# A change to a kernel

A Trainium2 kernel in raw Bass. Each change is traced through the code before it is run; then its result is given, and at the end why.

## The inputs

From the reference program:

~~~python
D_MODEL = 1024
BATCH = 1
SEQ = 128
DEPTH = 2
DEC_BATCH = 1
DEC_SEQ = 512
PAST_LEN = 128
GRID_W = 64
EPS = 1e-6
GLA_HEADS = 4
GLA_DK = 64
GLA_DV = 128
GLA_LOWRANK = 16
GLA_TAU = 16.0
GLA_CHUNK = 64
GLA_QK = GLA_HEADS * GLA_DK
GLA_V = GLA_HEADS * GLA_DV
POOL_GROUPS = 4
POOL_GROUP_DIM = 128
POOL_WINDOWS = (2, 4, 8, 16)
POOL_DIM = POOL_GROUPS * POOL_GROUP_DIM
IN0_DIM = 2 * GLA_QK + 2 * GLA_V + 2 * GLA_LOWRANK + POOL_DIM
MIX0_DIM = GLA_V + POOL_DIM
ATT_HEADS = 16
ATT_KV_HEADS = 4
ATT_HD = 64
ATT_WINDOW = 128
ATT_BLOCK = 128
ROPE_THETA = 10000.0
IN1_DIM = (ATT_HEADS + 2 * ATT_KV_HEADS) * ATT_HD
PEER_HEADS = 8
PEER_NKEYS = 128
PEER_N = PEER_NKEYS * PEER_NKEYS
PEER_QDIM = 256
PEER_HALF = PEER_QDIM // 2
PEER_TOPK = 16
PEER_TOK_BLOCK = 128
kernel_name = 'hybrid_flow_ctx_prefix_step'
~~~

The reference program's inputs, by name, type and shape:

~~~text
x_prompt: float32 [1, 128, 1024]
x_sample: float32 [1, 512, 1024]
state_l0_gla: float32 [1, 2, 4, 64, 128]
cache_l1_k: float32 [1, 128, 4, 64]
cache_l1_v: float32 [1, 128, 4, 64]
c: float32 [1, 1024]
c_ctx: float32 [1024]
l0_w_mod: float32 [1024, 6144]
l0_b_mod: float32 [6144]
l0_norm1: float32 [1024]
l0_w_in: float32 [1024, 2080]
l0_w_alpha_f: float32 [16, 256]
l0_b_alpha_f: float32 [256]
l0_w_alpha_b: float32 [16, 256]
l0_b_alpha_b: float32 [256]
l0_gla_norm: float32 [128]
l0_pool_w: float32 [4, 128, 128]
l0_pool_scale: float32 [512]
l0_w_out: float32 [1024, 1024]
l0_norm2: float32 [1024]
l0_peer_wq: float32 [1024, 2048]
l0_peer_keys: float32 [8, 2, 128, 128]
l0_peer_u: float32 [16384, 1024]
l0_peer_v: float32 [16384, 1024]
l1_w_mod: float32 [1024, 6144]
l1_b_mod: float32 [6144]
l1_norm1: float32 [1024]
l1_w_in: float32 [1024, 1536]
l1_q_norm: float32 [64]
l1_k_norm: float32 [64]
l1_sink: float32 [16]
l1_w_out: float32 [1024, 1024]
l1_norm2: float32 [1024]
l1_peer_wq: float32 [1024, 2048]
l1_peer_keys: float32 [8, 2, 128, 128]
l1_peer_u: float32 [16384, 1024]
l1_peer_v: float32 [16384, 1024]
~~~

## The kernel

This version passes the check below. Parts that the changes do not touch are left out, as marked.

~~~python
from contextlib import ExitStack
import numpy as np
import concourse.bass as bass
from concourse import mybir
F32 = mybir.dt.float32
I32 = mybir.dt.int32
U32 = mybir.dt.uint32
U8 = mybir.dt.uint8
ALU = mybir.AluOpType
ACT = mybir.ActivationFunctionType
AX = mybir.AxisListType
P = 128
D = 1024
DK = D // P
PROMPT_TILES = 1
LATENT_TILES = 4
TILES = PROMPT_TILES + LATENT_TILES
TOK = TILES * P
EPS = 1e-6
HEADS0, DKH, DV = 4, 64, 128
QK = HEADS0 * DKH
VW = HEADS0 * DV
LOWRANK = 16
POOL_WINDOWS = (2, 4, 8, 16)
IN0 = 2 * QK + 2 * VW + 2 * LOWRANK + VW
Q0, K0, V0, R0, Z0, PIN0 = 0, QK, 2 * QK, 2 * QK + VW, 2 * QK + 2 * VW, 2 * QK + 2 * VW + 2 * LOWRANK
LEVELS = 7
QH, KVH, HD = 16, 4, 64
# ... lines 29 to 33 left out
MODW = 6 * D
# ... lines 35 to 39 left out
    sums = np.zeros((2, LEVELS + 1, P, P), np.float32)
# ... lines 41 to 45 left out
        sums[0, lv] = np.where(upper, (u >= mid) & (u <= x), (u > x) & (u < mid))
        sums[1, lv] = np.where(upper, (u >= mid) & (u < x), (u >= x) & (u < mid))
# ... lines 48 to 51 left out
    sums[0, LEVELS] = u <= x
    sums[1, LEVELS] = u >= x
    masks = np.concatenate([masks[:, 0:1] + masks[:, 1:2], masks[:, 2:]], 1)
    key = np.stack([(u > x), (u < x)]).astype(np.float32)
    scale = np.float32(1 / 16)
# ... lines 57 to 62 left out
    for v, (first, last) in enumerate(((1, 1), (1, 0), (0, 0), (0, 1))):
# ... lines 64 to 73 left out
        src = np.arange(P)[:, None]
# ... lines 75 to 97 left out
    def __init__(self, nc, a, block, meeting):
        self.nc, self.a, self.block, self.meeting, self.meetings = nc, a, block, meeting, 0
        self.bg, self.fill = None, None
        self.cleared = []
    def meet(self, clear=()):
# ... lines 103 to 107 left out
        def _(act):
            act.drain().then_inc(meeting, 1)
            act.wait_ge(meeting, 4 * n)
        @self.block.vector
        def _(dve):
            dve.drain().then_inc(meeting, 1)
            dve.wait_ge(meeting, 4 * n)
        @self.block.tensor
        def _(pe):
            pe.drain().then_inc(meeting, 1)
            pe.wait_ge(meeting, 4 * n)
        @self.block.sync
        def _(sp):
            sp.drain().then_inc(meeting, 1)
            sp.wait_ge(meeting, 4 * n)
            for sem in clear:
                sp.sem_clear(sem)
        for sem in self.cleared:
            nc.release_semaphore(sem)
        self.cleared = list(clear)
class Stage:
    def __init__(self, core, tag, units=0, rate=None):
        self.core, self.tag, self.stack, self.sems = core, tag, ExitStack(), []
        self.units = units
        self.rate, self.on_pe, self.lead = rate if rate else (0.0, None, 0)
# ... lines 133 to 146 left out
    def tick(self, name, eng, unit):
        if self.core.fill and self.rate:
            self.core.fill.upto(name, eng, self.base + int(unit * self.rate))
    def sb(self, name, shape, dt=F32):
        return self.stack.enter_context(self.core.nc.sbuf_tensor(f"{self.tag}_{name}", shape, dt))
    def ps(self, name, shape):
        return self.stack.enter_context(self.core.nc.psum_tensor(f"{self.tag}_{name}", shape, F32))
    def sem(self, name):
        self.sems.append(self.core.nc.alloc_semaphore(f"{self.tag}_{name}"))
        return self.sems[-1]
class Order:
    def __init__(self, eng, sem):
        self.eng, self.sem, self.n = eng, sem, 0
# ... lines 160 to 163 left out
def broadcast_row(row):
    return row.partition_broadcast(P)
def cond_of(tiles):
    return 0 if tiles[0] < PROMPT_TILES else 1
def modulation_stage(core, layer, tag, silu, chunks, w_slots=2, rate=None, tokens_too=False):
    nc, a, env = core.nc, core.a, core.env
    CH = 512
    with Stage(core, tag, chunks, rate) as s:
# ... lines 172 to 175 left out
        part = s.sb("part", [P, 2, CH])
        pm = s.ps("pm", [P, 2, CH])
        ps = s.ps("ps", [P, 2, CH])
# ... lines 179 to 182 left out
        exp_done, dve_order, silu_done = s.sem("exp_done"), s.sem("dve_order"), s.sem("silu_done")
        mm_done, part_done, fold_mm, add_done = s.sem("mm_done"), s.sem("part_done"), s.sem("fold_mm"), s.sem("add_done")
        block = core.block
        @block.sync
        def _(sp):
# ... lines 188 to 193 left out
            bias = a[f"l{layer}_b_mod"]
# ... lines 195 to 210 left out
        def _(act):
            act.wait_ge(cond_in, 32)
            nc.scalar.activation(gate[:], cond[:], ACT.Exp, scale=-1.0).then_inc(exp_done, 1)
            for n in range(chunks):
                act.wait_ge(mm_done, n + 1)
                if n >= 2:
                    act.wait_ge(fold_mm, n - 1)
                nc.scalar.activation(part[:, n % 2, :], pm[:, n % 2, :], ACT.Copy).then_inc(part_done, 1)
                s.tick("scalar", act, n + 1)
# ... lines 220 to 259 left out
def quarter_sums(nc, out, silu, w):
    for k in range(DK):
        lo = 32 * (k % 4)
        mm = nc.tensor.matmul(out[lo:lo + 32, :], silu[:, k, :], w[:, k, :], start=(k < 4), stop=(k >= 4))
    return mm
def norm_stage(core, tag, tiles, layer, norm, which, hT, rate=None):
    nc, a, env = core.nc, core.a, core.env
    x, h, ident = env["x"], env["h"], env["ident"]
    conds = sorted({cond_of([t]) for t in tiles})
    row_of = [conds.index(cond_of([t])) for t in tiles]
    NT = len(tiles)
    base = layer * MODW + which * 3 * D
    with Stage(core, tag, NT, rate) as s:
        gain = s.sb("gain", [P, D])
        ma = s.sb("scale", [P, len(conds), D])
        mb = s.sb("shift", [P, len(conds), D])
        ss = s.sb("ss", [P, NT])
        ps = s.ps("ps", [P, 2, D])
        mod_in, sq_done, mean_done, sqrt_done = s.sem("mod_in"), s.sem("sq_done"), s.sem("mean_done"), s.sem("sqrt_done")
        dve_order, act_order, h_done, tr_done, hT_done = (s.sem("dve_order"), s.sem("act_order"), s.sem("h_done"),
                                                          s.sem("tr_done"), s.sem("hT_done"))
        block = core.block
        @block.sync
        def _(sp):
            sp.dma_start(gain[:], broadcast_row(norm)).then_inc(mod_in, 16)
            if tag == "p0_pnorm":
                env["early"].wait_rows(sp, 1, 2)
            for i, c in enumerate(conds):
                sp.dma_start(ma[:, i, :], broadcast_row(env["mods"][c, base + D:base + 2 * D])).then_inc(mod_in, 16)
                sp.dma_start(mb[:, i, :], broadcast_row(env["mods"][c, base:base + D])).then_inc(mod_in, 16)
# ... lines 290 to 319 left out
        def _(pe):
            for i, t in enumerate(tiles):
                pe.wait_ge(h_done, i + 1)
                if i >= 2:
                    pe.wait_ge(hT_done, i - 1)
                for k in range(DK):
                    mm = nc.tensor.transpose(ps[:, i % 2, k * P:(k + 1) * P], h[:, t, k * P:(k + 1) * P], ident[:])
                mm.then_inc(tr_done, 1)
                s.tick("tensor", pe, i + 1)
def projection_stage(core, tag, NT, hT, w_dram, n_out, chunk, out, rate=None):
    nc = core.nc
    n_chunks = n_out // chunk
    rows = out if isinstance(out, list) else [out[:, t, :] for t in range(NT)]
    with Stage(core, tag, n_chunks * NT, rate) as s:
        w = s.sb("w", [P, 2, DK, chunk])
        ps = s.ps("ps", [P, 4, 512])
        w_in = [s.sem(f"w_in{i}") for i in range(2)]
        mm_done, out_done = s.sem("mm_done"), s.sem("out_done")
        block = core.block
        @block.sync
        def _(sp):
            for n in range(n_chunks):
                if n >= 2:
                    sp.wait_ge(mm_done, (n - 1) * NT)
                sp.dma_start(w[:, n % 2].rearrange("p k n -> p (k n)"), w_dram[n]).then_inc(w_in[n % 2], 16)
# ... lines 345 to 358 left out
        def _(act):
            for n in range(n_chunks):
                for t in range(NT):
                    i = n * NT + t
                    act.wait_ge(mm_done, i + 1)
                    nc.scalar.activation(rows[t][:, n * chunk:(n + 1) * chunk], ps[:, i % 4, 0:chunk],
                                         ACT.Copy).then_inc(out_done, 1)
                    s.tick("scalar", act, i + 1)
        @block.vector
        def _(dve):
            for i in range(n_chunks * NT):
                if s.rate:
                    dve.wait_ge(mm_done, i + 1)
                s.tick("vector", dve, i + 1)
def output_stage(core, tag, tiles, layer, rows, w_dram, rate=None, w_slots=4, rT=None):
    nc, env = core.nc, core.env
    x, ident = env["x"], env["ident"]
    conds = sorted({cond_of([t]) for t in tiles})
    NT = len(tiles)
    CHUNKS, CH = 4, D // 4
    base = layer * MODW + 2 * D
    with Stage(core, tag, 2 * NT, rate) as s:
# ... lines 381 to 385 left out
        w_in = [s.sem(f"w_in{i}") for i in range(w_slots)]
        g_in, tr_done, rT_done = s.sem("g_in"), s.sem("tr_done"), s.sem("rT_done")
        chunk_done, gated, added = s.sem("chunk_done"), s.sem("gated"), s.sem("added")
        block = core.block
        @block.sync
        def _(sp):
            for n in range(CHUNKS):
                if n >= w_slots:
                    sp.wait_ge(chunk_done, n - w_slots + 1)
                sp.dma_start(w[:, n % w_slots].rearrange("p k n -> p (k n)"), w_dram[n]).then_inc(w_in[n % w_slots], 16)
                if n == 0 and tag == "p0_out":
                    env["early"].wait_rows(sp, 0)
                if n == 0:
                    for i, c in enumerate(conds):
                        sp.dma_start(g[:, i, :], broadcast_row(env["mods"][c, base:base + D])).then_inc(g_in, 16)
        @block.tensor
        def _(pe):
            def turn(t):
# ... lines 404 to 407 left out
                mm.then_inc(tr_done, 1)
            turn(0)
            for t in range(NT):
# ... lines 411 to 415 left out
                for n in range(CHUNKS):
                    if t == 0:
                        pe.wait_ge(w_in[n % w_slots], n // w_slots * 16 + 16)
# ... lines 419 to 425 left out
        def _(act):
            for t in range(NT):
                act.wait_ge(tr_done, t + 1)
                if t >= 2:
                    act.wait_ge(chunk_done, (t - 1) * CHUNKS)
                nc.scalar.activation(rT[:, t % 2], pt[:].rearrange("p (k n) -> p k n", k=DK),
                                     ACT.Copy).then_inc(rT_done, 1)
                s.tick("scalar", act, 2 * t + 1)
                s.tick("scalar", act, 2 * t + 2)
        @block.vector
        def _(dve):
            dve.wait_ge(g_in, 16 * len(conds))
            for t in range(NT):
                s.tick("vector", dve, 2 * t + 1)
                dve.wait_ge(chunk_done, (t + 1) * CHUNKS)
                old = rows[:, tiles[t], :]
                nc.vector.tensor_tensor(old, po[:, t % 2, :], g[:, conds.index(cond_of([tiles[t]])), :], ALU.mult).then_inc(gated, 1)
                dve.wait_ge(gated, t + 1)
                xt = x[:, tiles[t], :]
                nc.vector.tensor_tensor(xt, xt, old, ALU.add).then_inc(added, 1)
                s.tick("vector", dve, 2 * t + 2)
# ... lines 447 to 453 stand in the diff
        sixteenth = s.sb("sixteenth", [P, 1])
        u = s.sb("u", [P, 2 * QK])
        kx = s.sb("kx", [P, 2, QK])
        ku = s.sb("ku", [P, 2, QK])
# ... lines 458 to 464 stand in the diff
        act_order, dve_order = s.sem("act_order"), s.sem("dve_order")
        block = core.block
        @block.sync
        def _(sp):
            sp.wait_ge(wz_clear, 3)
            sp.dma_start(wz[0:LOWRANK, 0:QK], a["l0_w_alpha_f"]).then_inc(wz_in, 16)
            sp.dma_start(wz[LOWRANK:2 * LOWRANK, QK:2 * QK], a["l0_w_alpha_b"]).then_inc(wz_in, 16)
# ... lines 472 to 482 stand in the diff
                             cs[:, 0, 2 * d:2 * d + 2, :]).then_inc(st_out, 16)
            sp.wait_ge(st_out, 32)
        @block.tensor
        def _(pe):
            pe.wait_ge(wz_in, 80)
            def decays(t):
                if t:
                    pe.wait_ge(zt_done, t)
                nc.tensor.transpose(pz[0:2 * LOWRANK, 0:P], pr[:, t, Z0:Z0 + 2 * LOWRANK], env["ident"][:]).then_inc(zt_tr, 1)
                pe.wait_ge(zt_done, t + 1)
                if t:
                    pe.wait_ge(la_done, t)
                nc.tensor.matmul(pl[:], zT[:], wz[:], start=True, stop=True).then_inc(z_mm, 1)
            def states(t):
                pe.wait_ge(la_done, t + 1)
                if t:
                    pe.wait_ge(kx_done, t)
                    pe.wait_ge(eb_done, t)
# ... lines 501 to 503 left out
                mm.then_inc(k_mm, 1)
                for j in range(4):
                    mm = nc.tensor.matmul(pb[:, j:j + 1], la[:, t, j * P:(j + 1) * P], sixteenth[:], start=True, stop=True)
                mm.then_inc(b_mm, 1)
            def sums(t):
                pe.wait_ge(ku_done, t + 1)
                if t:
                    pe.wait_ge(c_done, t)
                for d in range(2):
                    for head in range(HEADS0):
                        lo = 64 * (head % 2)
# ... lines 515 to 517 left out
                mm.then_inc(c_mm, 1)
# ... lines 519 to 526 left out
        def _(act):
            order = Order(act, act_order)
            act.wait_ge(wz_clear, 3)
            def decays(t):
                act.wait_ge(zt_tr, t + 1)
                if t:
                    act.wait_ge(z_mm, t)
                nc.scalar.activation(zT[0:2 * LOWRANK, :], pz[0:2 * LOWRANK, 0:P], ACT.Copy).then_inc(zt_done, 1)
                act.wait_ge(z_mm, t + 1)
                if t:
                    act.wait_ge(la_done, t)
                order(nc.scalar.activation(u[:], pl[:], ACT.Abs))
                order(nc.scalar.activation(u[:], u[:], ACT.Exp, scale=-1.0))
                nc.scalar.activation(u[:], u[:], ACT.Ln, bias=1.0).then_inc(l_done, 1)
            decays(0)
            for t in range(NT):
                act.wait_ge(k_mm, t + 1)
                if t:
                    act.wait_ge(ku_done, t)
                nc.scalar.activation(kx[:].rearrange("p d n -> p (d n)"), pk[:], ACT.Exp).then_inc(kx_done, 1)
                act.wait_ge(b_mm, t + 1)
                nc.scalar.activation(eb[:, t, :], pb[:, 0:4], ACT.Exp).then_inc(eb_done, 1)
# ... lines 549 to 552 left out
        def _(dve):
            order = Order(dve, dve_order)
            nc.vector.memset(wz[:], 0.0).then_inc(wz_clear, 1)
            nc.vector.memset(zT[2 * LOWRANK:, :], 1.0).then_inc(wz_clear, 1)
            nc.vector.memset(sixteenth[:], 1.0 / 16).then_inc(wz_clear, 1)
            def decays(t):
                dve.wait_ge(l_done, t + 1)
                nc.vector.scalar_tensor_tensor(la[:, t, :], pl[:], 0.0, u[:], ALU.min, ALU.subtract).then_inc(la_done, 1)
            decays(0)
            for t in range(NT):
                dve.wait_ge(kx_done, t + 1)
                if t:
                    dve.wait_ge(c_mm, t)
                k_rows = pr[:, t, K0:K0 + QK].unsqueeze(1).to_broadcast([P, 2, QK])
                nc.vector.tensor_tensor(ku[:], kx[:], k_rows, ALU.mult).then_inc(ku_done, 1)
                if t + 1 < NT:
                    decays(t + 1)
# ... lines 570 to 587 stand in the diff
    HALVES = 2
    UN = len(which) * HALVES
    SUBS = 2 * UN
    SL = LEVELS + 1
    CUT = 4
    BATCH = 3
    with Stage(core, tag, 2 * SUBS, rate) as s:
        wsum = s.sb("wsum", [P, 2, SL, P])
        mask = s.sb("mask", [P, 2, 2 * BATCH, P], U8)
# ... lines 597 to 612 left out
        const_in, gn_in, tr_done, qkT_done, d_mm, e_done, qe_done, ke_done = (
            s.sem(n) for n in ("const_in", "gn_in", "tr_done", "qkT_done", "d_mm", "e_done", "qe_done", "ke_done"))
# ... lines 615 to 617 left out
        block = core.block
# ... lines 619 to 622 left out
        def _(sp):
            sp.dma_start(gn[:], broadcast_row(a["l0_gla_norm"])).then_inc(gn_in, 16)
            sp.dma_start(wsum[:], a["k_level_sums"]).then_inc(const_in, 16)
            sp.dma_start(mask[:], a["k_level_masks"]).then_inc(const_in, 16)
        @block.tensor
        def _(pe):
            def turn(n):
# ... lines 630 to 633 left out
                    mm = nc.tensor.transpose(pt[:, j, :], pr[:, t, (2 * j + half) * P:(2 * j + half + 1) * P], env["ident"][:])
                mm.then_inc(tr_done, 1)
# ... lines 636 to 645 left out
            def scores(u, b):
# ... lines 647 to 653 left out
                def level(slot, lv, s0, t0, size):
                    for hh in range(2):
                        lo = 64 * hh
# ... lines 657 to 659 left out
                if b == 0:
                    if d == 0:
                        for hh in range(2):
                            lo = 64 * hh
# ... lines 664 to 675 left out
            def values(n):
# ... lines 677 to 680 left out
                for hh in range(2):
                    head, lo = 2 * half + hh, 64 * hh
# ... lines 683 to 747 left out
        def _(dve):
            order = Order(dve, dve_order)
            def scale(u, b):
                n, d = divmod(u, 2)
                t, half = place(n)
                lo, hi = (0, CUT) if b == 0 else (CUT, LEVELS)
# ... lines 754 to 789 left out
            def rows(i):
# ... lines 791 to 823 left out
def pool_stage(core, tag, tiles, which, pr, mix, rate=None):
    nc, a = core.nc, core.a
    NT = len(tiles)
    G = len(POOL_WINDOWS)
    with Stage(core, tag, len(which), rate) as s:
# ... lines 829 to 833 left out
        py = s.ps("py", [P, 2, VW])
        const_in, d_mm, d_done, y_mm, y_done = (s.sem(n) for n in ("const_in", "d_mm", "d_done", "y_mm", "y_done"))
        block = core.block
        @block.sync
        def _(sp):
            sp.dma_start(band[:], a["k_pool"]).then_inc(const_in, 16)
            sp.dma_start(pw[:], a["l0_pool_w"].rearrange("g i o -> i g o")).then_inc(const_in, 16)
            sp.dma_start(psc[:], broadcast_row(a["l0_pool_scale"])).then_inc(const_in, 16)
        @block.tensor
        def _(pe):
            pe.wait_ge(const_in, 48)
            for i, t in enumerate(which):
                first, last = t == 0, t == NT - 1
# ... lines 847 to 866 left out
        def _(act):
            for i in range(len(which)):
                act.wait_ge(d_mm, i + 1)
                if i >= 2:
                    act.wait_ge(y_mm, i - 1)
                nc.scalar.activation(dT[:, i % 2], pd[:, i % 2], ACT.Copy).then_inc(d_done, 1)
                s.tick("scalar", act, i + 1)
        @block.vector
        def _(dve):
            dve.wait_ge(const_in, 48)
            for i, t in enumerate(which):
                dve.wait_ge(y_mm, i + 1)
                nc.vector.tensor_tensor(mix[:, tiles[t], VW:], py[:, i % 2, :], psc[:], ALU.mult).then_inc(y_done, 1)
                s.tick("vector", dve, i + 1)
def qk_stage(core, tag, tiles, which, pr, qT, kT, vc, rate=None):
    nc, a, env = core.nc, core.a, core.env
    NT = len(which)
    prompt = cond_of(tiles) == 0
# ... lines 885 to 902 left out
        block = core.block
# ... lines 904 to 1003 left out
                        mm = nc.tensor.transpose(pq[:, j, :], pr[:, which[t], j * P:(j + 1) * P], env["ident"][:])
# ... lines 1005 to 1008 left out
                    mm = nc.tensor.transpose(pk[:, j, :], kd[:, j].rearrange("p u d -> p (u d)"), env["ident"][:])
                mm.then_inc(k_tr, 1)
def attention_stage(core, tag, tiles, which, pr, qT, kT, vc, rows, rate=None):
    nc, a, env = core.nc, core.a, core.env
    NT = len(tiles)
    prompt = cond_of(tiles) == 0
# ... lines 1015 to 1025 left out
    with Stage(core, tag, UN, rate) as s:
# ... lines 1027 to 1036 left out
        const_in, s_mm, max_done, neg_done, exp_done, tr_done, pT_done, o_mm, es_done, row_done, dve_order = (
            s.sem(n) for n in ("const_in", "s_mm", "max_done", "neg_done", "exp_done", "tr_done", "pT_done", "o_mm",
                               "es_done", "row_done", "dve_order"))
        block = core.block
        @block.sync
        def _(sp):
            sp.dma_start(win[:], a["k_window"]).then_inc(const_in, 16)
            sp.dma_start(sink[:], broadcast_row(a["l1_sink"])).then_inc(const_in, 16)
            sp.wait_ge(const_in, 32)
# ... lines 1046 to 1069 left out
                    mm = nc.tensor.transpose(ptr[:, n % 2, j, :], sc[:, n % 2, j * P:(j + 1) * P], env["ident"][:])
# ... lines 1071 to 1094 left out
        def _(act):
            for n in range(UN):
                t, head = divmod(n, QH)
# ... lines 1098 to 1103 left out
                nc.scalar.activation(es[:, t % 2, head:head + 1], sink[:, head:head + 1], ACT.Exp,
                                     bias=mx[:, n % 2:n % 2 + 1]).then_inc(es_done, 1)
# ... lines 1106 to 1108 left out
        def _(dve):
            order = Order(dve, dve_order)
            dve.wait_ge(const_in, 32)
            def largest(n):
                t, head = divmod(n, QH)
# ... lines 1114 to 1150 left out
def query_stage(core, tag, NT, layer, hT, qT, keys, keys_in, rate=None, w_slots=4):
# ... lines 1152 to 1159 left out
        block = core.block
        wv = a[f"l{layer}_peer_wq"]
        @block.sync
        def _(sp):
            for n in range(HC):
                if n >= w_slots:
                    sp.wait_ge(q_mm, n - w_slots + 1)
                sp.dma_start(w[:, n % w_slots].rearrange("p k n -> p (k n)"), wv[n]).then_inc(w_in[n % w_slots], 16)
            sp.dma_start(keys[:, 0:HC * NKEYS], a[f"l{layer}_peer_keys"].rearrange("p h n -> p (h n)")).then_inc(keys_in, 16)
            sp.dma_start(keys[:, HC * NKEYS:], a["k_count"]).then_inc(keys_in, 16)
        @block.tensor
        def _(pe):
            for n in range(HC):
                pe.wait_ge(w_in[n % w_slots], n // w_slots * 16 + 16)
                if n >= 2:
                    pe.wait_ge(qT_done, n - 1)
                for k in range(DK):
                    mm = nc.tensor.matmul(pq[:, n % 2, 0:tok], w[:, n % w_slots, k, :], hT[:, k, :], start=(k == 0), stop=(k == DK - 1))
                mm.then_inc(q_mm, 1)
                s.tick("tensor", pe, n + 1)
        @block.scalar
        def _(act):
            for n in range(HC):
                act.wait_ge(q_mm, n + 1)
                nc.scalar.activation(qT[:, n, :], pq[:, n % 2, 0:tok], ACT.Copy).then_inc(qT_done, 1)
                s.tick("scalar", act, n + 1)
        @block.vector
        def _(dve):
            for n in range(HC):
                if rate:
                    dve.wait_ge(q_mm, n + 1)
                s.tick("vector", dve, n + 1)
def select_stage(core, tag, tile, at, qT, keys, keys_in, experts, gates, rate=None):
# ... lines 1193 to 1196 left out
    with Stage(core, tag, 21, rate) as s:
# ... lines 1198 to 1212 left out
        s_mm, dve_order, shifted, exp_done = (s.sem(n) for n in ("s_mm", "dve_order", "shifted", "exp_done"))
        block = core.block
        @block.tensor
        def _(pe):
            pe.wait_ge(keys_in, 32)
            for n in range(HC):
                mm = nc.tensor.matmul(pscore[:, n, :], qT[:, n, at * P:(at + 1) * P], keys[:, n * NKEYS:(n + 1) * NKEYS], start=True, stop=True)
            mm.then_inc(s_mm, 1)
            for u in range(21):
                s.tick("tensor", pe, u + 1)
        @block.scalar
        def _(act):
            for u in range(14):
                s.tick("scalar", act, u + 1)
            act.wait_ge(shifted, 1)
            nc.scalar.activation(ts[:], ts[:], ACT.Exp).then_inc(exp_done, 1)
# ... lines 1229 to 1232 left out
            def tick():
                unit[0] += 1
                s.tick("vector", dve, unit[0])
# ... lines 1236 to 1301 left out
class Experts:
# ... lines 1303 to 1306 left out
    def __init__(self, core, mem):
        nc = core.nc
        self.core, self.goal, self.limit, self.first, self.added, self.ended, self.opened = core, 0, 0, 0, 0, 0, 0
# ... lines 1310 to 1319 left out
        self.g2 = mem.sb("g2", [P, D])
        self.py = mem.stack.enter_context(nc.psum_tensor("sum_rows", [P, D], F32))
# ... lines 1322 to 1327 left out
        self.sum_done, self.order, self.zero_done = new("sum_done"), new("order"), new("zero_done")
# ... lines 1329 to 1334 left out
        core, nc = self.core, self.core.nc
        @core.block.gpsimd
        def _(pool):
            for q, (layer, t) in enumerate(self.sequence):
                pool.wait_ge(self.selected, q + 1)
                for n in range(SLOTS):
                    rnd, r = divmod(q * SLOTS + n, RING)
                    pool.wait_ge(self.used[r], rnd + 1)
                    nc.gpsimd.indirect_dma_start(self.ring[:, r, :], None, core.a[f"l{layer}_uv"],
                                                 bass.IndirectOffsetOnAxis(ap=self.experts[:, t, n:n + 1], axis=0)
                                                 ).then_inc(self.row_in[r], 16)
# ... lines 1346 to 1361 left out
    def weigh(self, act, rnd, r, layer, diagonal):
# ... lines 1363 to 1368 left out
        nc.scalar.activation(self.wt[:, r:r + 1], self.wt[:, r:r + 1], ACT.Copy, scale=gate).then_inc(self.wt_done, 1)
# ... lines 1370 to 1407 left out
    def end_tile(self, dve, q, t, last_add):
# ... lines 1409 to 1413 left out
        nc.vector.tensor_tensor(self.yv[:], self.yv[:], self.py[:], ALU.add).then_inc(self.order, 1)
        dve.wait_ge(self.order, 2 * q + 1)
        nc.vector.tensor_tensor(self.yv[:], self.yv[:], self.g2[:], ALU.mult).then_inc(self.order, 1)
        dve.wait_ge(self.order, 2 * q + 2)
        nc.vector.tensor_tensor(x, x, self.yv[:], ALU.add).then_inc(self.tile_done, 1)
    def prepare(self):
        nc, block = self.core.nc, self.core.block
        @block.vector
        def _(dve):
            nc.vector.memset(self.zero[:], 0.0).then_inc(self.zero_done, 1)
            for r in range(RING):
                dve.sem_inc(self.used[r], 1)
    def load_gate(self, layer, c):
        core, nc = self.core, self.core.nc
        core.meet()
        with Stage(core, f"g2_{layer}_{c}") as s:
            g_in = s.sem("g_in")
# ... lines 1431 to 1438 stand in the diff
        return {"vector": self.core.block.vector, "scalar": self.core.block.scalar, "tensor": self.core.block.tensor}[name]
    def allow(self, tiles):
        self.limit = tiles * SLOTS
    def turn_tile(self, dve, q):
        if self.ended < q:
            self.end_tile(dve, q - 1, self.sequence[q - 1][1], self.last_add)
            self.ended = q
        self.last_add = None
# ... lines 1447 to 1455 left out
        layer, t = self.sequence[q]
# ... lines 1457 to 1484 left out
                def _(eng):
                    self.upto(name, eng, goal)
# ... lines 1487 to 1494 left out
        before = self.owners.count("tensor")
# ... lines 1496 to 1517 left out
    def rounds(self, name, eng, first, last, layer, before, at):
        mine = [r for r in range(RING) if r not in self.on_pe]
        with eng.Fori(first, last) as i:
            def add(r):
# ... lines 1522 to 1540 left out
        before = self.owners.count("tensor")
# ... lines 1542 to 1559 left out
class Early:
    MOD_STEPS, MOD_FIRST, MOD_CH, MOD_CHUNKS = 11, 4, 512, 12
    STEPS = MOD_STEPS + 29
    CH = IN0 // 5
    def __init__(self, core, bg, tiles):
        nc = core.nc
        self.core, self.tiles, self.goal, self.on_pe = core, tiles, 0, None
        self.done = {"vector": 0, "scalar": 0, "tensor": 0}
        flat = bg.ring[:].rearrange("p r n -> p (r n)")
        size, rows = DK * self.CH, DK * P * len(tiles)
# ... lines 1570 to 1572 left out
        self.gain, self.scale, self.shift = (flat[:, at + i * D:at + (i + 1) * D] for i in range(3))
        part, silu, mod_w = at + 3 * D, at + 4 * D, DK * self.MOD_CH
        self.part = flat[:, part:part + 2 * self.MOD_CH].rearrange("p (b n) -> p b n", b=2)
# ... lines 1576 to 1578 left out
        self.ss, self.ps = bg.wt[:, 0:len(tiles)], bg.py
        new = lambda name: nc.alloc_semaphore(f"early_{name}")
        self.rows_in, self.sq_done, self.mean_done, self.sqrt_done = new("rows_in"), new("sq_done"), new("mean_done"), new("sqrt_done")
        self.order, self.h_done, self.tr_done, self.hT_done = new("order"), new("h_done"), new("tr_done"), new("hT_done")
# ... lines 1583 to 1586 left out
    def wait_rows(self, sp, *rows):
        for i in rows:
            sp.wait_ge(self.stored[i], 16)
    def mod_step(self, name, eng, n):
        nc, chunks = self.core.nc, self.MOD_CHUNKS - self.MOD_FIRST
        CH = self.MOD_CH
# ... lines 1593 to 1619 left out
    def load(self):
        core, nc, a = self.core, self.core.nc, self.core.a
        met = 4 * core.meetings
        mods, c = core.env["mods"], cond_of(self.tiles)
        @core.block.gpsimd
        def _(pool):
            pool.wait_ge(core.meeting, met)
            first, chunks, wv = self.MOD_FIRST, self.MOD_CHUNKS - self.MOD_FIRST, a["l0_w_mod"]
# ... lines 1628 to 1652 left out
    def step(self, name, eng, n):
# ... lines 1654 to 1658 left out
        tiles, NT = self.tiles, len(self.tiles)
# ... lines 1660 to 1692 left out
        else:
            if 3 <= n < 7:
# ... lines 1695 to 1699 left out
                    mm = nc.tensor.transpose(self.ps[:, k * P:(k + 1) * P], h[:, tiles[i], k * P:(k + 1) * P], self.core.env["ident"][:])
                mm.then_inc(self.tr_done, 1)
# ... lines 1702 to 1730 left out
                def _(eng):
                    self.upto(name, eng, goal)
    def finish(self):
        self.align(self.STEPS)
        core = self.core
        @core.block.tensor
        def _(pe):
            pe.wait_ge(self.out_done, 5 * len(self.tiles))
def layer0_rows(core, tag, tiles, pr, rates):
    NT = len(tiles)
# ... lines 1741 to 1744 left out
def layer0_decays(core, tag, tiles, pr, la, st, rates):
    with Stage(core, f"{tag}_wk") as u:
        wk = u.sb("wk", [P, 2, P])
        decay_stage(core, f"{tag}_decay", tiles, pr, la, st, wk, rates["decay"])
# ... lines 1749 to 1753 left out
    NT = len(tiles)
# ... lines 1755 to 1758 left out
def joined_rows(core, tag, some, some_pr, others, others_pr, rates):
    a = core.a
    tiles = some + others
    NT = len(tiles)
    with Stage(core, f"{tag}_atth") as t:
        hT = t.sb("hT", [P, DK, NT * P])
        norm_stage(core, f"{tag}_norm", tiles, 1, a["l1_norm1"], 0, hT, rates["norm"])
        rows = [some_pr[:, i, :] for i in range(len(some))] + [others_pr[:, i, :] for i in range(len(others))]
        projection_stage(core, f"{tag}_in", NT, hT, a["l1_w_in"], IN1, IN1 // 4, rows, rates["in"])
def turned_queries(pr):
    return pr[:, :, 0:QH * HD].rearrange("p t (j n) -> p t j n", j=QH // 2)
def queries(core, tag, tiles, layer, qT, keys, keys_in, rates, w_slots=4):
    a = core.a
    NT = len(tiles)
    with Stage(core, f"{tag}_h") as t:
# ... lines 1774 to 1785 stand in the diff
    bg.allow(q0 + 1)
    output_stage(core, f"{tag}_out", tiles, layer, core.env["h"], core.a[f"l{layer}_w_out"], rates["out"])
    with Stage(core, f"{tag}q") as q:
        qT, keys, keys_in = q.sb("qT", [P, 2 * PH, len(tiles) * P]), q.sb("keys", [P, 2 * PH * NKEYS + 2 * TOPK]), q.sem("keys_in")
        queries(core, tag, tiles, layer, qT, keys, keys_in, rates)
        for i, t in enumerate(tiles):
            select_stage(core, f"{tag}_select{t}", t, i, qT, keys, keys_in, bg.experts, bg.gates, rates["select" if i else "first select"])
            bg.allow(q0 + 2 + i)
def joint_experts(core, tag, tiles, layer, q0, rates, spare):
    bg, a = core.bg, core.a
# ... lines 1796 to 1799 left out
    with Stage(core, f"{tag}q") as q:
        qT, keys, keys_in = q.sb("qT", [P, 2 * PH, len(tiles) * P]), q.sb("keys", [P, 2 * PH * NKEYS + 2 * TOPK]), q.sem("keys_in")
        norm_stage(core, f"{tag}_pnorm", tiles, layer, a[f"l{layer}_norm2"], 1, hT, rates["norm"])
        query_stage(core, f"{tag}_query", len(tiles), layer, hT, qT, keys, keys_in, rates["query"])
        for i, t in enumerate(tiles):
            select_stage(core, f"{tag}_select{t}", t, i, qT, keys, keys_in, bg.experts, bg.gates, rates["select" if i else "first select"])
            bg.allow(q0 + 2 + i)
NO_ROWS = dict.fromkeys(("norm", "in", "decay", "gla", "pool", "out", "query", "select", "qk", "attend"))
PE_0, PE_2, PE_4, PE_5, PE_6, PE_8 = (places_on_pe(n) for n in (0, 2, 4, 5, 6, 8))
EARLY_RATES = {"norm": (1.0, None, 2), "in": (1.2, None, 1), "decay": (1.0, None, 1), "gla": (1.0, None, 1), "pool": (1.0, None, 1),
# ... lines 1810 to 1816 stand in the diff
LATENT_RATES = {"norm": (3.0, PE_4, 5), "in": (1.0, PE_0, 4), "qk": (1.125, PE_4, 5), "attend": (2.25, PE_5, 3), "out": (3.0, PE_0, 4),
                "query": (0.9, PE_0, 2), "first select": (2.0, PE_8, 3), "select": (2.1, PE_8, 3)}
JOINT_RATES = {"norm": (3.0, PE_4, 5), "in": (1.4, PE_0, 4), "qk": (1.125, PE_4, 5), "attend": (2.25, PE_5, 3), "out": (4.0, PE_0, 4),
               "query": (0.7, PE_0, 2), "first select": (2.0, PE_8, 3), "select": (2.1, PE_8, 3)}
def program(nc, a):
    prompt, latents = list(range(PROMPT_TILES)), list(range(PROMPT_TILES, TILES))
    first, others = latents[0], latents[1:]
    mods = nc.dram_tensor("mods", (2, 2 * MODW), F32).ap()
    with ExitStack() as outer:
        meeting = outer.enter_context(nc.semaphore("meeting"))
        core = Core(nc, a, outer.enter_context(nc.Block()), meeting)
        mem = outer.enter_context(Stage(core, "core"))
        env = core.env = {"mods": mods}
        env.update(x=mem.sb("x", [P, TILES, D]), h=mem.sb("h", [P, TILES, D]), ident=mem.sb("ident", [P, P]), fold=mem.sb("fold", [P, 2]))
        bg = Experts(core, mem)
        core.bg = bg
        bg.prepare()
        early = env["early"] = Early(core, bg, latents)
        modulation_stage(core, 0, "mod0", early.silu, early.MOD_FIRST, early.MOD_FIRST, tokens_too=True)
        with Stage(core, "s0_mix") as m:
            pr = early.pr = m.sb("pr", [P, LATENT_TILES, IN0])
            core.fill = early
            early.load()
            bg.gather_all()
            with Stage(core, "p0_mix") as p:
                p_pr, p_la = p.sb("pr", [P, PROMPT_TILES, IN0]), p.sb("la", [P, PROMPT_TILES, 2 * QK])
# ... lines 1843 to 1857 stand in the diff
            bg.load_gate(0, 1)
        other_experts(core, "s0b", latents[1:], 0, 1, REST_RATES)
        with Stage(core, "mod1_c") as m:
            modulation_stage(core, 1, "mod1", m.sb("silu", [P, DK, 32])[:], early.MOD_CHUNKS, 2, (2.5, PE_0, 3))
        with Stage(core, "s1_att") as m:
            pr = m.sb("pr", [P, LATENT_TILES, IN1])
            qT, kT, vc = turned_queries(pr), m.sb("kT", [P, KVH, LATENT_TILES + 1, P]), m.sb("vc", [P, KVH * HD])
            half = LATENT_TILES // 2
            spare = pr[:, half:, :].rearrange("p t n -> p (t n)")
# ... lines 1867 to 1894 left out
    a, env = core.a, core.env
# ... lines 1896 to 1898 left out
        def _(sp):
            sp.dma_start(a["out_prompt"].rearrange("o p d -> p (o d)"), env["x"][:, 0, :]).then_inc(stored, 16)
            sp.dma_start(a["out_sample"].rearrange("o (t p) d -> p (o t) d", p=P), env["x"][:, 1:TILES, :]).then_inc(stored, 16)
            sp.wait_ge(stored, 32)
# ... lines 1903 to 1916 left out
    for layer in range(2):
# ... lines 1918 to 1945 left out
~~~

## The check

Each version is built for the chip and then run in the instruction-level simulator with its race detector on. The run must end, and the outputs must be finite and agree with the reference within bounds. A version can fail by a data race, a semaphore race, a deadlock, NaN or inf, wrong values, a read of memory that it has not written, or a refusal by the build. The simulator fills memory that was never written with NaN and refuses most reads of bytes that still belong to an earlier tile. The race detector takes semaphore waits and drains, with what follows from them, as order. Queue order serves between TensorE's matmuls and transposes, except in the row-tile case below; on another engine it does not order a compute instruction's write after an earlier compute instruction's read, whatever the distance. It also counts as data races, when nothing orders them, two engines on one PSUM bank and 32-partition quadrant, reads included; two matmuls from different row tiles of one tiling mode into one bank and quadrant; and two Pool instructions in which different Q7 cores both read or both write the same 16 partitions, the cores being counted from each operand's start partition. A wait on an engine's compute instruction covers its earlier compute instructions. Most reads of SBUF or PSUM bytes last written under another tensor's name are refused, padding included.

## Change 1, to the kernel above

~~~diff
--- before.py
+++ after.py
@@ -447,7 +447,6 @@
 def decay_stage(core, tag, tiles, pr, la, st, wsum_key, rate=None):
     nc, a, env = core.nc, core.a, core.env
     NT = len(tiles)
-    prompt = cond_of(tiles) == 0
     with Stage(core, tag, NT, rate) as s:
         wz = s.sb("wz", [2 * LOWRANK + 1, 2 * QK])
         zT = s.sb("zT", [2 * LOWRANK + 1, P])
@@ -458,7 +457,7 @@
         eb = s.sb("eb", [P, NT, 4])
         cs = s.sb("cs", [P, NT, 4, DV])
         pl, pk, pb, pc, pz = (s.ps(n, [P, 512]) for n in ("pl", "pk", "pb", "pc", "pz"))
-        wz_clear, wz_in, st_in, st_out = s.sem("wz_clear"), s.sem("wz_in"), s.sem("st_in"), s.sem("st_out")
+        wz_clear, wz_in, st_out = s.sem("wz_clear"), s.sem("wz_in"), s.sem("st_out")
         zt_tr, zt_done, z_mm, l_done, la_done = (s.sem(n) for n in ("zt_tr", "zt_done", "z_mm", "l_done", "la_done"))
         k_mm, kx_done, ku_done, b_mm, eb_done, c_mm, c_done = (
             s.sem(n) for n in ("k_mm", "kx_done", "ku_done", "b_mm", "eb_done", "c_mm", "c_done"))
@@ -472,11 +471,6 @@
             sp.dma_start(wz[2 * LOWRANK:, 0:QK], a["l0_b_alpha_f"].unsqueeze(0)).then_inc(wz_in, 16)
             sp.dma_start(wz[2 * LOWRANK:, QK:2 * QK], a["l0_b_alpha_b"].unsqueeze(0)).then_inc(wz_in, 16)
             sp.dma_start(wsum_key[:], a["k_key_sums"]).then_inc(wz_in, 16)
-            for d, first in () if prompt else ((0, 0), (1, LATENT_TILES - 1)):
-                sp.dma_start(st[:, d, first], a["state_l0_gla"][0, d].rearrange("(hh hp) k v -> (hp k) hh v", hp=2)
-                             ).then_inc(st_in, 16)
-            if not prompt:
-                return
             sp.wait_ge(c_done, 1)
             for d in range(2):
                 sp.dma_start(a["out_state"][0, d].rearrange("(hh hp) k v -> (hp k) hh v", hp=2),
@@ -570,18 +564,158 @@
                 dve.wait_ge(c_mm, t + 1)
                 nc.vector.tensor_copy(cs[:, t].rearrange("p j v -> p (j v)"), pc[:]).then_inc(c_done, 1)
                 s.tick("vector", dve, t + 1)
-            if prompt:
-                return
+class Ahead:
+    def __init__(self, core, tiles):
+        nc, h = core.nc, core.env["h"]
+        rows = 2 * LOWRANK + 1
+        self.core = core
+        self.wz = h[0:rows, tiles[0], 0:2 * QK]
+        self.wsum_key = h[:, tiles[0], 2 * QK:2 * QK + 2 * P].rearrange("p (d n) -> p d n", d=2)
+        self.sixteenth = h[:, tiles[0], 2 * QK + 2 * P:2 * QK + 2 * P + 1]
+        self.zT = h[0:rows, tiles[1], 0:len(tiles) * P]
+        self.u = h[:, tiles[2]:tiles[3] + 1, :].rearrange("p t (b n) -> p (t b) n", b=2)
+        self.clear, self.wz_in, self.gate_in = (nc.alloc_semaphore(f"ahead_{n}") for n in ("clear", "wz_in", "gate_in"))
+    def load(self):
+        core, nc, a = self.core, self.core.nc, self.core.a
+        early, gate_at = core.env["early"], 5 * D
+        @core.block.vector
+        def _(dve):
+            dve.wait_ge(early.tr_done, len(early.tiles))
+            nc.vector.memset(self.wz, 0.0).then_inc(self.clear, 1)
+            nc.vector.memset(self.zT[2 * LOWRANK:, :], 1.0).then_inc(self.clear, 1)
+            nc.vector.memset(self.sixteenth, 1.0 / 16).then_inc(self.clear, 1)
+        @core.block.sync
+        def _(sp):
+            sp.wait_ge(self.clear, 3)
+            sp.dma_start(self.wz[0:LOWRANK, 0:QK], a["l0_w_alpha_f"]).then_inc(self.wz_in, 16)
+            sp.dma_start(self.wz[LOWRANK:2 * LOWRANK, QK:2 * QK], a["l0_w_alpha_b"]).then_inc(self.wz_in, 16)
+            sp.dma_start(self.wz[2 * LOWRANK:, 0:QK], a["l0_b_alpha_f"].unsqueeze(0)).then_inc(self.wz_in, 16)
+            sp.dma_start(self.wz[2 * LOWRANK:, QK:2 * QK], a["l0_b_alpha_b"].unsqueeze(0)).then_inc(self.wz_in, 16)
+            sp.dma_start(self.wsum_key, a["k_key_sums"]).then_inc(self.wz_in, 16)
+            early.wait_rows(sp, 2, 3)
+            sp.dma_start(core.bg.g2[:], broadcast_row(core.env["mods"][0, gate_at:gate_at + D])).then_inc(self.gate_in, 16)
+def latent_decay_stage(core, tag, tiles, pr, la, st, ahead, rate):
+    nc, a, env = core.nc, core.a, core.env
+    NT = len(tiles)
+    with Stage(core, tag, NT + 2, rate) as s:
+        ku = s.sb("ku", [P, 2, 2, QK])
+        eb = s.sb("eb", [P, NT, 4])
+        cs = s.sb("cs", [P, NT, 4, DV])
+        pz, pb, pl, pc = s.ps("pz", [P, 512]), s.ps("pb", [P, 512]), s.ps("pl", [P, 2, 512]), s.ps("pc", [P, 2, 512])
+        st_in, zt_tr, zt_done, z_mm = (s.sem(n) for n in ("st_in", "zt_tr", "zt_done", "z_mm"))
+        abs_done, min_done, exp_done, l_done, la_done = (s.sem(n) for n in ("abs_done", "min_done", "exp_done", "l_done", "la_done"))
+        k_mm, kx_done, ku_done, b_mm, eb_done, c_mm, c_done = (
+            s.sem(n) for n in ("k_mm", "kx_done", "ku_done", "b_mm", "eb_done", "c_mm", "c_done"))
+        st_done = s.sem("st_done")
+        block = core.block
+        @block.sync
+        def _(sp):
+            for d, first in ((0, 0), (1, LATENT_TILES - 1)):
+                sp.dma_start(st[:, d, first], a["state_l0_gla"][0, d].rearrange("(hh hp) k v -> (hp k) hh v", hp=2)
+                             ).then_inc(st_in, 16)
+        @block.tensor
+        def _(pe):
+            def states(t):
+                pe.wait_ge(la_done, t // 2 + 1)
+                if t >= 2:
+                    pe.wait_ge(kx_done, t - 1)
+                for d in range(2):
+                    mm = nc.tensor.matmul(pl[:, t % 2, d * QK:(d + 1) * QK], ahead.wsum_key[:, d, :], la[:, t, d * QK:(d + 1) * QK],
+                                          start=True, stop=True)
+                mm.then_inc(k_mm, 1)
+                for j in range(4):
+                    mm = nc.tensor.matmul(pb[:, 4 * t + j:4 * t + j + 1], la[:, t, j * P:(j + 1) * P], ahead.sixteenth,
+                                          start=True, stop=True)
+                mm.then_inc(b_mm, 1)
+            def sums(t):
+                pe.wait_ge(ku_done, t + 1)
+                if t >= 2:
+                    pe.wait_ge(c_done, t - 1)
+                for d in range(2):
+                    for head in range(HEADS0):
+                        lo = 64 * (head % 2)
+                        j = 2 * d + head // 2
+                        mm = nc.tensor.matmul(pc[lo:lo + 64, t % 2, j * DV:(j + 1) * DV], ku[:, t % 2, d, head * DKH:(head + 1) * DKH],
+                                              pr[:, t, V0 + head * DV:V0 + (head + 1) * DV], start=True, stop=True)
+                mm.then_inc(c_mm, 1)
+            for t in range(NT):
+                mm = nc.tensor.transpose(pz[0:2 * LOWRANK, t * P:(t + 1) * P], pr[:, t, Z0:Z0 + 2 * LOWRANK], env["ident"][:])
+            mm.then_inc(zt_tr, 1)
+            pe.wait_ge(ahead.wz_in, 80)
+            pe.wait_ge(ahead.clear, 3)
+            pe.wait_ge(zt_done, 1)
+            for t in range(NT):
+                if t >= 2:
+                    pe.wait_ge(abs_done, t - 1)
+                    pe.wait_ge(min_done, t - 1)
+                nc.tensor.matmul(pl[:, t % 2, :], ahead.zT[:, t * P:(t + 1) * P], ahead.wz, start=True, stop=True).then_inc(z_mm, 1)
+            s.tick("tensor", pe, 1)
+            states(0)
+            for t in range(NT):
+                if t + 1 < NT:
+                    states(t + 1)
+                sums(t)
+                s.tick("tensor", pe, t + 2)
+        @block.scalar
+        def _(act):
+            act.wait_ge(zt_tr, 1)
+            nc.scalar.activation(ahead.zT[0:2 * LOWRANK, :], pz[0:2 * LOWRANK, 0:NT * P], ACT.Copy).then_inc(zt_done, 1)
+            for t in range(NT):
+                act.wait_ge(z_mm, t + 1)
+                nc.scalar.activation(ahead.u[:, t, :], pl[:, t % 2, :], ACT.Abs).then_inc(abs_done, 1)
+            for pair in range(2):
+                act.wait_ge(abs_done, 2 * pair + 2)
+                part = ahead.u[:, 2 * pair:2 * pair + 2, :]
+                nc.scalar.activation(part, part, ACT.Exp, scale=-1.0).then_inc(exp_done, 1)
+            for pair in range(2):
+                act.wait_ge(exp_done, pair + 1)
+                part = ahead.u[:, 2 * pair:2 * pair + 2, :]
+                nc.scalar.activation(part, part, ACT.Ln, bias=1.0).then_inc(l_done, 1)
+            s.tick("scalar", act, 1)
+            for t in range(NT):
+                act.wait_ge(k_mm, t + 1)
+                nc.scalar.activation(ahead.u[:, t, :], pl[:, t % 2, :], ACT.Exp).then_inc(kx_done, 1)
+                if t == NT - 1:
+                    act.wait_ge(b_mm, NT)
+                    nc.scalar.activation(eb[:].rearrange("p t j -> p (t j)"), pb[:, 0:4 * NT], ACT.Exp).then_inc(eb_done, 1)
+                s.tick("scalar", act, t + 2)
+        @block.vector
+        def _(dve):
+            def keep(t):
+                dve.wait_ge(c_mm, t + 1)
+                nc.vector.tensor_copy(cs[:, t].rearrange("p j v -> p (j v)"), pc[:, t % 2, :]).then_inc(c_done, 1)
+            for t in range(NT):
+                dve.wait_ge(z_mm, t + 1)
+                nc.vector.tensor_scalar_min(la[:, t, :], pl[:, t % 2, :], 0.0).then_inc(min_done, 1)
+            s.tick("vector", dve, 1)
+            for pair in range(2):
+                dve.wait_ge(l_done, pair + 1)
+                dve.wait_ge(min_done, 2 * pair + 2)
+                part = la[:, 2 * pair:2 * pair + 2, :]
+                nc.vector.tensor_tensor(part, part, ahead.u[:, 2 * pair:2 * pair + 2, :], ALU.subtract).then_inc(la_done, 1)
+            for t in range(NT):
+                dve.wait_ge(kx_done, t + 1)
+                if t >= 2:
+                    dve.wait_ge(c_mm, t - 1)
+                k_rows = pr[:, t, K0:K0 + QK].unsqueeze(1).to_broadcast([P, 2, QK])
+                nc.vector.tensor_tensor(ku[:, t % 2], ahead.u[:, t, :].rearrange("p (d n) -> p d n", d=2), k_rows, ALU.mult
+                                        ).then_inc(ku_done, 1)
+                if t:
+                    keep(t - 1)
+                s.tick("vector", dve, t + 2)
+            keep(NT - 1)
             dve.wait_ge(st_in, 32)
-            dve.wait_ge(eb_done, NT)
+            dve.wait_ge(eb_done, 1)
             dve.wait_ge(c_done, NT)
+            dve.wait_ge(ahead.gate_in, 16)
             for i in range(LATENT_TILES - 1):
+                if i:
+                    dve.wait_ge(st_done, 4 * i)
                 for d, (src, dst) in enumerate(((i, i + 1), (LATENT_TILES - 1 - i, LATENT_TILES - 2 - i))):
                     for hh in range(2):
                         j = 2 * d + hh
-                        order(nc.vector.scalar_tensor_tensor(st[:, d, dst, hh, :], st[:, d, src, hh, :],
-                                                             eb[:, src, j:j + 1],
-                                                             cs[:, src, j, :], ALU.mult, ALU.add))
+                        nc.vector.scalar_tensor_tensor(st[:, d, dst, hh, :], st[:, d, src, hh, :], eb[:, src, j:j + 1],
+                                                       cs[:, src, j, :], ALU.mult, ALU.add).then_inc(st_done, 1)
 def gla_stage(core, tag, tiles, which, pr, la, st, mix, rate=None):
     nc, a, env = core.nc, core.a, core.env
     latent = cond_of(tiles) == 1
@@ -1431,8 +1565,6 @@
             base = layer * MODW + 5 * D
             @core.block.sync
             def _(sp):
-                if layer == 0 and c == 0:
-                    core.env["early"].wait_rows(sp, 3)
                 sp.dma_start(self.g2[:], broadcast_row(core.env["mods"][c, base:base + D])).then_inc(g_in, 16)
                 sp.wait_ge(g_in, 16)
     def engine(self, name):
@@ -1774,12 +1906,14 @@
         hT = t.sb("hT", [P, DK, NT * P])
         norm_stage(core, f"{tag}_pnorm", tiles, layer, a[f"l{layer}_norm2"], 1, hT, rates["norm"])
         query_stage(core, f"{tag}_query", NT, layer, hT, qT, keys, keys_in, rates["query"], w_slots)
-def first_experts(core, tag, tile, layer, rates, w_slots=4):
+def first_experts(core, tag, tile, layer, rates, ahead=None, w_slots=4):
     bg = core.bg
     output_stage(core, f"{tag}_out", [tile], layer, core.env["h"], core.a[f"l{layer}_w_out"], rates["out"], w_slots)
     with Stage(core, f"{tag}q") as q:
         qT, keys, keys_in = q.sb("qT", [P, 2 * PH, P]), q.sb("keys", [P, 2 * PH * NKEYS + 2 * TOPK]), q.sem("keys_in")
         queries(core, tag, [tile], layer, qT, keys, keys_in, rates, w_slots)
+        if ahead is not None:
+            ahead.load()
         select_stage(core, f"{tag}_select", tile, 0, qT, keys, keys_in, bg.experts, bg.gates, rates["select"])
 def other_experts(core, tag, tiles, layer, q0, rates):
     bg = core.bg
@@ -1810,7 +1944,7 @@
                "out": (0.5, None, 1), "query": (0.0, None, 0), "select": (0.6, None, 1)}
 PROMPT_RATES = {"norm": (3.0, PE_4, 5), "in": (2.0, PE_0, 4), "qk": (0.625, PE_4, 5), "attend": (2.25, PE_5, 3), "out": (3.0, PE_2, 4),
                 "query": (0.6, PE_0, 2), "select": (2.1, PE_8, 3)}
-FIRST_RATES = {"norm": (2.0, PE_4, 5), "decay": (3.0, PE_4, 3), "gla": (1.6, PE_6, 4), "pool": (2.0, PE_2, 4),
+FIRST_RATES = {"norm": (2.0, PE_4, 5), "decay": (2.0, PE_8, 0), "gla": (1.6, PE_6, 4), "pool": (2.0, PE_2, 4),
                "out": (2.0, PE_0, 4), "query": (1.0, PE_0, 2), "select": (0.8, PE_8, 3)}
 REST_RATES = {"norm": (3.0, PE_4, 5), "gla": (2.0, PE_6, 4), "pool": (2.0, PE_2, 4), "out": (3.0, PE_0, 4), "query": (2.0, PE_0, 2),
               "first select": (1.5, PE_8, 3), "select": (2.1, PE_8, 3)}
@@ -1843,15 +1977,15 @@
                 layer0_rows(core, "p0", prompt, p_pr, EARLY_RATES)
                 layer0_decays(core, "p0", prompt, p_pr, p_la, None, EARLY_RATES)
                 layer0_mix(core, "p0", prompt, [0], p_pr, p_la, None, EARLY_RATES)
-            first_experts(core, "p0", 0, 0, EARLY_RATES)
+            ahead = Ahead(core, latents)
+            first_experts(core, "p0", 0, 0, EARLY_RATES, ahead)
             early.finish()
             core.fill = bg
-            bg.load_gate(0, 0)
             bg.allow(1)
             la, st = m.sb("la", [P, LATENT_TILES, 2 * QK]), m.sb("st", [P, 2, LATENT_TILES, 2, DV])
-            layer0_decays(core, "s0", latents, pr, la, st, FIRST_RATES)
+            latent_decay_stage(core, "s0_decay", latents, pr, la, st, ahead, FIRST_RATES["decay"])
             layer0_mix(core, "s0a", latents, [0], pr, la, st, FIRST_RATES)
-            first_experts(core, "s0a", first, 0, FIRST_RATES, 3)
+            first_experts(core, "s0a", first, 0, FIRST_RATES, None, 3)
             bg.allow(2)
             layer0_mix(core, "s0b", latents, [1, 2, 3], pr, la, st, REST_RATES)
             bg.finish(0)
~~~

### Trace

1. Hunks in order.
- `decay_stage` loses `prompt`, `st_in`, the state loads, and the early returns around the output DMAs and the state scan. It is now prompt-only.
- New `Ahead` places `wz`, `wsum_key`, `sixteenth`, `zT` and `u` inside `h` of the four latent tiles. It adds semaphores `clear`, `wz_in` and `gate_in`, and it loads `bg.g2`.
- New `latent_decay_stage` has SBUF tensors `ku`, `eb`, `cs`, PSUM tensors `pz` (1 bank), `pb` (1), `pl` (2), `pc` (2), and semaphores including `abs_done`, `min_done` and `st_done`.
- `load_gate` loses its row wait. `first_experts` gains `ahead`. FIRST_RATES "decay" changes. The program drops `load_gate(0, 0)` and its meeting.

2. Prompt `decay_stage`. With NT = 1, `decays(0)` runs once and `c_done` reaches 1. The sync queue's `sp.wait_ge(c_done, 1)` is met, then two stores raise `st_out` to 32. No printed line still names `st_in` or `prompt`. The DVE scan that waited on `st_in` has gone together with the loads. The count is consistent.

3. Shapes in `Ahead`. The rows number 33. `wz` takes columns 0 to 511 of tile 1, `wsum_key` 512 to 767, and `sixteenth` column 768. `zT` takes columns 0 to 511 of tile 2. `u` is tiles 3 and 4, viewed as [P, 4, 512]. These regions are disjoint and within D = 1024. The memset of `zT[32:, :]` starts at partition 32 and covers one row. The Vector engine may write all of these.

4. Is `h` free when the memsets run? They wait for `early.tr_done` at `len(early.tiles)` = 4. Early's printed transposes of `h[:, tiles[i], ...]` increment it once per tile, so four means that all four tiles have been read. The prompt's norm and output use `h` of tile 0 only. The memsets are ordered after those reads.

5. Could that wait hang DVE? The transposes are early steps 3 to 6 after MOD_STEPS = 11, so 18 steps must have been issued, including DVE's share. The printed rates, leads not counted, give about 1 + 6 + 1 + 8 + 1 + 1 + 1 = 19 before the query. PE's select ticks come after `s_mm`, and by the printed lines those matmuls do not depend on DVE's select work. The alignment code is left out, so this is not proved, but no printed line makes a cycle.

6. Are the DMA counts right? Sync waits for `clear` 3, then issues five loads: 5 × 16 = 80, which matches `pe.wait_ge(ahead.wz_in, 80)`. The loads follow the zeroing. PE also waits for `clear` 3 before it reads `zT` row 32 and `sixteenth`. The gate DMA waits for early's stored rows 2 and 3 and raises `gate_in` to 16. DVE waits for that before the stage ends, and `bg.allow(1)` keeps the background on tile 0 until later, so `end_tile` should not read `g2` early.

7. Does the lost meeting expose `pr`? `early.finish` makes PE wait for `out_done` at 20, and PE reads `pr` only after that. DVE reads the K columns of `pr` after `kx_done`, which follows `k_mm`, which follows PE's wait. That chain orders them. How Pool holds the gathers off early's part of the ring is in lines left out.

8. PSUM space: 1 + 1 + 2 + 2 = 6 banks, and `sum_rows` holds 2. The eight banks suffice. SBUF use falls, since `u`, `wz`, `zT` and `kx` no longer take stage space.

9. The first use of `pl`, by hand. PE issues matmul t = 0 into `pl[:, 0, :]`, z_mm = 1, and t = 1 into `pl[:, 1, :]`, z_mm = 2. At t = 2 it waits for `abs_done` 1 and `min_done` 1, and at t = 3 for 2 and 2. Each overwrite is therefore ordered after both readers of the slot.

10. How are the two readers ordered with each other? ACT runs `act.wait_ge(z_mm, t + 1)` and then `nc.scalar.activation(ahead.u[:, t, :], pl[:, t % 2, :], ACT.Abs)`. DVE runs `dve.wait_ge(z_mm, t + 1)` and then `tensor_scalar_min(la[:, t, :], pl[:, t % 2, :], 0.0)`. For t = 0 both are released by z_mm = 1, and both read all 128 partitions of bank `pl[:, 0, :]`. Does DVE wait for `abs_done`, or ACT for `min_done`? `abs_done` is waited on by PE and by ACT itself, while `min_done` is waited on by PE and by DVE's later subtract. Nothing orders Abs(0) with min(0). The same pair recurs at t = 1 in the other bank, then at t = 2 and t = 3.

11. Is read against read harmless? The check counts two engines on one bank and quadrant, reads included. The Trainium skill's PSUM page says that a ScalarE read beside a VectorE read on one bank and quadrant raises PSUM_COLLISION and that colliding readers mostly get wrong data. The removed path avoided this: DVE read `pl` only after `l_done`, which follows ACT's Abs through `order`. The fault stands.

12. The remaining places. `states(0)` rewrites `pl[:, 0]` after `la_done` 1. That subtract follows `l_done` 1, and the first Ln follows all four Abs on ACT's queue; it also sits behind all four mins on DVE, and a wait on an engine's compute instruction covers its earlier compute instructions. Slot reuse by `states(2)` waits for `kx_done` 1. ACT's Exp into `u[:, t]` follows `k_mm` t + 1, hence the subtract that read that pair.

13. `ku` has two slots, and DVE waits for `c_mm` t − 1 at t ≥ 2. For `pc`, `sums(2)` waits for `c_done` 1, which `keep(0)` gives at DVE's t = 1, so no cycle forms. `pb` is read only once `b_mm` reaches 4, after PE's last write. In the scan, `st_done` at 4·i covers each step's four writes, and the initial states come under `st_in` 32. These places close.

14. Weighing. The unordered Abs and min reads of one `pl` bank share one release, `z_mm`, on every schedule, and they come at the stage's first tile. The build has no evident reason to refuse, and the unseen early alignment is only a possible hang. The forecast is a data race in the form of a PSUM bank conflict between ScalarE and VectorE on `pl[:, 0, :]`.

Verdict before the run: it fails with a data race (chance of passing: 4 in 100).

### Result

The version failed with a data race.

~~~text
PsumBankConflict: PSUM bank conflict (core 0): Activation READ(s0_decay_pl) and the earlier DVE READ(s0_decay_pl) both use PSUM bank 4, partitions 0-31, and nothing orders them: the earlier instruction is DVE instruction #250 and engine Activation is only synchronized with DVE instructions through #249.
Prior Instruction I-7407 : DVE TensorScalarPtr wait:S[s0_decay_z_mm]>=1 out=[dt.float32@s0_mix_la_set:[[2048, 128], [1, 512]]] in=[dt.float32@s0_decay_pl_set:[[1024, 128], [1, 512]], 0] op0=AluOpType.min reverse0=False op1=AluOpType.bypass reverse1=False apply_transpose=False is_tensor_scalar_addr=False is_scalar_tensor_tensor=False is_tensor_tensor_scan=False negate_second_output=False  update:S[s0_decay_min_done]++1
Current Instruction I-7325 : ACT Activation wait:S[s0_decay_z_mm]>=1 out=[dt.float32@core_h_set+3072:[[5120, 128], [1, 512]]] in=[dt.float32@s0_decay_pl_set:[[1024, 128], [1, 512]], 0, 1, 0] func=ActivationFunctionType.Abs  update:S[s0_decay_abs_done]++1
~~~

## Trying a fix

Step 10 found this fault. The message's pair is DVE I-7407 (min, #250) and Activation I-7325 (Abs), both released by `s0_decay_z_mm` >= 1. Activation is synchronized only through DVE #249. The repair must order the two reads; a DVE wait on `abs_done` does so for every t.

~~~diff
--- before.py
+++ after.py
@@ -687,4 +687,5 @@
             for t in range(NT):
                 dve.wait_ge(z_mm, t + 1)
+                dve.wait_ge(abs_done, t + 1)
                 nc.vector.tensor_scalar_min(la[:, t, :], pl[:, t % 2, :], 0.0).then_inc(min_done, 1)
             s.tick("vector", dve, 1)
~~~

Abs(t) now completes before min(t) starts, and matmul t + 2 still waits for both readers, so the next Abs on that bank is ordered too. Abs waits only for `z_mm`, which needs mins of earlier tiles, so no cycle forms. Space and increments stay unchanged. The remaining risk is a second fault hidden behind this one, in the dropped meeting, the early ring or the left-out alignment; the printed chains look closed. Chance of passing: 82 in 100.

The patched version passed the check.

The run confirms that `dve.wait_ge(abs_done, t + 1)` orders the two reads in all four tiles and that no second fault hid behind them in the simulator; the patched version was not run on a chip. The patch cures the fault. It gives up the overlap of Abs and min on one tile, keeps the rest of the change, and makes PE's `abs_done` wait redundant, since `min_done` now implies it.

## Why change 1 failed

The rule that two engines' reads of one PSUM bank and quadrant conflict stands in the check and in the Trainium skill's PSUM page, which measured ScalarE and VectorE reads colliding on trn2, with error 1004 and mostly wrong data. A chip would be harmed whenever the two reads overlap (not run). Before the change, DVE read `pl` only after `l_done`, which ACT raises after its Abs.

The trace in hindsight. Steps 9 and 10 decided it: slot reuse was ordered after both readers, and the readers were not ordered with each other. Step 11 applied the right rule.

Recounted, these hold: five loads give 80 in step 6, the PSUM total in step 8 fills eight banks, and `st_done` rises by 4 per scan step in step 13. Step 12's order of the Abs reads before `states(0)` holds through ACT's queue and `l_done`.

Step 5 rested on left-out alignment lines, and step 7 left the Pool gathers to other lines that are not printed. Step 6's "should not read `g2` early" also leaned on unseen background code. The patched version keeps all of these unchanged and passed, so they raise no simulator fault; that says nothing about a chip.

To carry over. When a change lets ScalarE and VectorE both access one PSUM bank and 32-partition quadrant, reads and disjoint columns included, check that one access is ordered after the other's completion, by a direct wait or through a chain of waits; a shared wait on the matmul, with PE waiting for both before reuse, leaves two reads unordered on one bank.
